# A change to a kernel

A Trainium2 kernel in raw Bass. Each change is traced through the code before it is run; then its result is given, and at the end why.

## The inputs

From the reference program:

~~~python
D_MODEL = 2048
BATCH = 1
SEQ = 512
DEPTH = 1
DEC_BATCH = 8
DEC_SEQ = 8
PAST_LEN = 1024
PAGE_SIZE = 128
N_HEADS = 8
HEAD_DIM = 64
V_DIM = 2 * HEAD_DIM
QK_COLS = N_HEADS * 2 * HEAD_DIM
ATTN_WIDTH = N_HEADS * V_DIM
Q_BLOCK = 128
SUBLN_EPS = 1e-5
MASK_VALUE = -1e30
POOL_WINDOWS = (2, 4, 8, 16)
N_POOL_GROUPS = len(POOL_WINDOWS)
POOL_WIDTH = D_MODEL // 2
POOL_GROUP_DIM = POOL_WIDTH // N_POOL_GROUPS
POOL_STATE = max(POOL_WINDOWS) - 1
N_BRANCHES = 2
GATE_COLS = N_BRANCHES * D_MODEL
IN_COLS = 2 * QK_COLS + ATTN_WIDTH + POOL_WIDTH + GATE_COLS
PEER_HEADS = 8
PEER_KEYS = 128
PEER_EXPERTS = PEER_KEYS * PEER_KEYS
PEER_HALF = 128
PEER_QDIM = 2 * PEER_HALF
PEER_TOPK = 16
PEER_BLOCK = 128
NORM_EPS = 1e-6
kernel_name = "diffattn_pool_peer_hybrid_step"
~~~

The reference program's inputs, by name, type and shape:

~~~text
x_prompt: float32 [1, 512, 2048]
x_sample: float32 [8, 8, 2048]
cache_k: float32 [1, 80, 128, 8, 2, 64]
cache_v: float32 [1, 80, 128, 8, 128]
state_pool: float32 [1, 8, 15, 1024]
page_table: int32 [8, 8]
norm1_g: float32 [1, 2048]
w_in: float32 [1, 2048, 8192]
b_gate: float32 [1, 4096]
lambda_q1: float32 [1, 64]
lambda_k1: float32 [1, 64]
lambda_q2: float32 [1, 64]
lambda_k2: float32 [1, 64]
subln_g: float32 [1, 128]
w_attn_branch: float32 [1, 1024, 2048]
pool_w: float32 [1, 4, 256, 256]
pool_scale: float32 [1, 1024]
w_pool_branch: float32 [1, 1024, 2048]
w_out: float32 [1, 2048, 2048]
norm2_g: float32 [1, 2048]
w_peer_q: float32 [1, 2048, 2048]
peer_sub_keys: float32 [1, 8, 2, 128, 128]
peer_u: float32 [1, 16384, 2048]
peer_v: float32 [1, 16384, 2048]
norm_f_g: float32 [2048]
~~~

## The kernel

This version passes the check below. Parts that the changes do not touch are left out, as marked.

~~~python
import math
import numpy as np
import concourse.bass as bass
from concourse import mybir
from contextlib import ExitStack
F = mybir.dt.float32
R = mybir.dt.float32r
I32 = mybir.dt.int32
U32 = mybir.dt.uint32
ALU = mybir.AluOpType
ACT = mybir.ActivationFunctionType
AX = mybir.AxisListType
P = 128
D = 2048
KD = D // P
SEQ, DB, DT = 512, 8, 8
NS = DB * DT
T = SEQ + NS
TH = T // 2
TB = 5
# ... lines 21 to 24 left out
PH, PK, TOPK = 8, 128, 16
# ... lines 26 to 28 left out
T_Q, T_K, T_V, T_P, T_G = 0, 8, 16, 24, 32
N_IN = 64
N_BR, N_OUT, N_PQ = 16, 16, 16
G_BR = N_IN
G_OUT = G_BR + N_BR
G_PQ = G_OUT + N_OUT
# ... lines 35 to 41 stand in the diff
def hybrid_step(nc, x_prompt, x_sample, cache_k, cache_v, state_pool, page_table, norm1_g, w_in, b_gate,
                lambda_q1, lambda_k1, lambda_q2, lambda_k2, subln_g, w_attn_branch, pool_w, pool_scale,
                w_pool_branch, w_out, norm2_g, w_peer_q, peer_sub_keys, peer_u, peer_v, norm_f_g,
                y_prompt, y_sample, k_prompt, v_prompt, pool_prompt, k_sample, v_sample, pool_sample):
    ctx = ExitStack()
    with ctx:
        ctx.enter_context(nc.allow_non_contiguous_dma("columns of gains and biases"))
        BASE = (nc.sbuf_base + 63) // 64 * 64
        U = KD * T * 4
        A_ACT, A_MAIN = 0, 2 * U
        A_RING = 3 * U
        A_CONST = A_RING + 6 * KD * P * 4
        A_X = A_CONST + 4352
        class Region:
            def __init__(self, at, end):
                self.at, self.end = BASE + at, BASE + end
            def __call__(self, name, shape, dt=F):
                size = int(np.prod(shape[1:])) * 4
                t = nc.alloc_sbuf_tensor_at(name, shape, dt, offset=self.at)
                self.at += (size + 31) // 32 * 32
                assert self.at <= self.end, (name, self.at - self.end)
                return t
        END = nc.sbuf_usable_end // 32 * 32 - BASE
# ... lines 65 to 67 left out
        main = Region(A_MAIN, A_RING)("main", [P, KD, T])
        r = Region(A_RING, A_CONST)
        w_raw = [r(f"w_raw{s}", [P, KD, P]) for s in range(2)]
        w_hi = [r(f"w_hi{s}", [P, KD, P], R) for s in range(2)]
        w_lo = [r(f"w_lo{s}", [P, KD, P], R) for s in range(2)]
# ... lines 73 to 77 left out
        iota_f = r("iota_f", [P, P])
# ... lines 79 to 92 left out
        tmp = r("tmp", [P, 2, T])
# ... lines 94 to 124 left out
        pw = Region(A_MAIN + U // 2, A_RING)("pw", [P, 2, 256])
        r = Region(A_X, END)
        r("tmp__", [P, 3, T])
        back = r("back", [P, 4, T])
        mtmp = r("mtmp", [P, 2, T])
        r = Region(A_X, END)
        r("tmp___", [P, 2, T])
        iaT = r("iaT", [P, T])
        ibT = r("ibT", [P, T])
# ... lines 134 to 146 stand in the diff
        tp = r("tp", [P, PH, TOPK], U32)
# ... lines 148 to 161 stand in the diff
        r = Region(A_RING, A_CONST)
        v_raw = [r(f"v_raw{s}", [P, D]) for s in range(2)]
        wx_hi = [r(f"wx_hi{s}", [P, T], R) for s in range(4)]
        wx_lo = [r(f"wx_lo{s}", [P, T], R) for s in range(4)]
        r = Region(A_X, END)
        a_back = [r(f"a_back{s}", [P, T]) for s in range(2)]
        g_back = [r(f"g_back{s}", [P, T // GB, GB]) for s in range(2)]
        wx = [r(f"wx{s}", [P, T]) for s in range(2)]
        y_rows = Region(A_ACT, A_MAIN)("y_rows", [P, TB, D])
        pair = [ctx.enter_context(nc.psum_tensor(f"pair{i}", [P, 2, 512], F)) for i in range(4)]
        def halves(n):
            return pair[n][:, :, 0:TH]
# ... lines 174 to 179 stand in the diff
        ck = cache_k.rearrange("l n s h c d -> (l n s) (h c d)")
        cv = cache_v.rearrange("l n s h e -> (l n s) (h e)")
        u_tiles = peer_u.rearrange("l (i j) d -> (l i) j d", j=PK)
        v_tiles = peer_v.rearrange("l (i j) d -> (l i) j d", j=PK)
        def sem(name):
            return ctx.enter_context(nc.semaphore(name))
        const_in = sem("const_in")
        pool_const = sem("pool_const")
        vec_const = sem("vec_const")
        lam_exp, lam_dots = sem("lam_exp"), sem("lam_dots")
        chain = sem("chain")
        x_loaded = [sem(f"x_loaded{s}") for s in range(2)]
        xt_mm, xt_ev_act, xt_ev_dve = sem("xt_mm"), sem("xt_ev_act"), sem("xt_ev_dve")
        xT_saved = sem("xT_saved")
        raw_in = [sem(f"raw_in{s}") for s in range(2)]
        hi_done, lo_done, tile_done = sem("hi_done"), sem("lo_done"), sem("tile_done")
        out_act, out_dve = sem("out_act"), sem("out_dve")
        nat_mm, nat_ev = sem("nat_mm"), sem("nat_ev")
        k_out, v_out = sem("k_out"), sem("v_out")
        gate_out = [sem(f"gate_out{s}") for s in range(2)]
        pool_in, pool_t_mm, pool_t_ev = sem("pool_in"), sem("pool_t_mm"), sem("pool_t_ev")
        pool_d = sem("pool_d")
        pool_out = sem("pool_out")
        pw_in, pw_mm, pw_val, pw_hi, pw_ev = (sem(n) for n in ("pw_in", "pw_mm", "pw_val", "pw_hi", "pw_ev"))
        pa_s, pa_max, pa_exp, pa_a, pa_tmm, pa_tev, pa_o, pa_oev = (
            sem(n) for n in ("pa_s", "pa_max", "pa_exp", "pa_a", "pa_tmm", "pa_tev", "pa_o", "pa_oev"))
        kp_in = [sem(f"kp_in{s}") for s in range(K_RING)]
        vp_in = [sem(f"vp_in{s}") for s in range(PAGES)]
        sa_qd, sa_tmm, sa_tev_a, sa_tev_d, sa_s, sa_max, sa_exp, sa_p, sa_ptmm, sa_cp, sa_aT, sa_o, sa_oev = (
            sem(n) for n in ("sa_qd", "sa_tmm", "sa_tev_a", "sa_tev_d", "sa_s", "sa_max", "sa_exp", "sa_p",
                             "sa_ptmm", "sa_cp", "sa_aT", "sa_o", "sa_oev"))
        NORMS = ("n1", "sub", "n2", "nf")
        sq_done, sq_used, n_var, n_sqrt, n_val, n_hi, n_lo = (
            {k: sem(f"{n}_{k}") for k in NORMS} for n in ("sq_done", "sq_used", "n_var", "n_sqrt", "n_val", "n_hi", "n_lo"))
        back_in = [sem(f"back_in{s}") for s in range(2)]
        merged_sum, mg_hi, mg_lo = sem("merged_sum"), sem("mg_hi"), sem("mg_lo")
        rows_in = sem("rows_in")
        sk_in = [sem(f"sk_in{s}") for s in range(2)]
        sk_tmm, sk_tev, q_evd, sc_mm, sc_ev, top_done = (
# ... lines 219 to 226 stand in the diff
        v_in = [sem(f"v_in{s}") for s in range(2)]
        ag_in = [sem(f"ag_in{s}") for s in range(2)]
        v_hid, v_lod, wx_val, wx_hid, wx_lod, vt_done, acc_ps, acc_done = (
            sem(n) for n in ("v_hid", "v_lod", "wx_val", "wx_hid", "wx_lod", "vt_done", "acc_ps", "acc_done"))
        yt_mm, yt_ev, y_out = sem("yt_mm"), sem("yt_ev"), sem("y_out")
# ... lines 232 to 234 left out
        def ring_source(g):
            if g < G_BR:
                return [(w_in[0, :, g * P:(g + 1) * P].rearrange("(k p) c -> p k c", p=P), 0, KD)]
            if g < G_OUT:
                c = slice((g - G_BR) * P, (g - G_BR + 1) * P)
# ... lines 240 to 253 left out
        def split_waits_norm(eng, key, done):
            eng.wait_ge(n_hi[key], done)
            eng.wait_ge(n_lo[key], done)
        @block.sync
        def _(sp):
            for s in range(2):
                sp.dma_start(x_in[:, s, :], x_prompt[0, s * P:(s + 1) * P, :]).then_inc(x_loaded[s], 16)
            def load_tile(g):
                if g >= 2:
                    sp.wait_ge(lo_done, g - 1)
                for src, k0, n in ring_source(g):
                    sp.dma_start(w_raw[g % 2][:, k0:k0 + n, :], src).then_inc(raw_in[g % 2], 16)
            for i, v in enumerate((lambda_q1, lambda_k1, lambda_q2, lambda_k2)):
                sp.dma_start(lam_raw[:, i, :], v.broadcast_to([P, HD])).then_inc(const_in, 16)
            for dst, src in ((g1c, norm1_g), (g2c, norm2_g), (gfc, norm_f_g), (subgc, subln_g),
                             (pscale_c, pool_scale), (bgate_c, b_gate)):
                sp.dma_start(dst[:, :], col_view(src, P)).then_inc(const_in, 16)
            sp.dma_start(page_i[:, :], page_table.rearrange("b g -> (b g)").unsqueeze(0)
                         .broadcast_to([P, DB * PAGES])).then_inc(const_in, 16)
            load_tile(0)
            load_tile(1)
            for tb in range(2, TB):
                sp.wait_ge(xt_mm, tb - 1)
                src = x_prompt[0, tb * P:(tb + 1) * P, :] if tb < 4 else x_sample.rearrange("b t d -> (b t) d")
# ... lines 278 to 292 stand in the diff
                    return ap[:, m, :] if isinstance(m, int) else ap[:, bass.ds(m, 1), :].rearrange("p a d -> p (a d)")
                sp.dma_start(v_raw[s][:, :], one(v_tiles, n)).then_inc(v_in[s], 16)
                sp.dma_start(a_back[s][:, :], one(gelu_dram.rearrange("j i t -> i j t"), n)).then_inc(ag_in[s], 16)
                g = gmat_dram.rearrange("b i j t -> i b j t")
                g = g[:, :, n, :] if isinstance(n, int) else g[:, :, bass.ds(n, 1), :].rearrange("i b j t -> i b (j t)")
                sp.dma_start(g_back[s][:, :, :], g).then_inc(ag_in[s], 16)
            sp.wait_ge(a_done, N_U)
            for s in range(2):
# ... lines 301 to 306 stand in the diff
                load_v(i, i)
            with sp.Fori(1, N_U // 4) as q:
                for i in range(4):
                    sp.wait_ge(v_lod, q * 4 + (i - 1))
                    sp.wait_ge(wx_val, q * 4 + (i - 1))
                    load_v(q * 4 + i, i)
            sp.wait_ge(yt_ev, 2 * KD)
            sp.dma_start(y_prompt[0].rearrange("(b p) d -> p b d", p=P), y_rows[:, 0:4, :]).then_inc(y_out, 16)
            sp.dma_start(y_sample.rearrange("b t d -> (b t) d"), y_rows[0:NS, 4, :]).then_inc(y_out, 16)
            sp.wait_ge(y_out, 32)
        @block.gpsimd
        def _(pool):
# ... lines 319 to 332 left out
            pool.wait_ge(xt_ev_act, TB)
            pool.wait_ge(xt_ev_dve, TB)
            pool.dma_start(xT_dram.rearrange("k p t -> p k t"), main[:, :, :]).then_inc(xT_saved, 16)
# ... lines 336 to 344 left out
            for n in range(32):
                pool.wait_ge(out_act, 8 + n + 1)
                pool.dma_start(gate_dram[n], tmp[:, n % 2, :]).then_inc(gate_out[n % 2], 16)
# ... lines 348 to 390 left out
                else:
                    pool.wait_ge(out_dve, 24 + m - 1)
                pool.dma_start(back[:, m % 2, :], xT_dram[m]).then_inc(back_in[m % 2], 16)
            pool.wait_ge(out_dve, 24 + N_OUT)
            for t in range(N_PQ):
# ... lines 396 to 420 stand in the diff
                    pool.wait_ge(wx_lod, n - 1)
                pool.wait_ge(ag_in[s], 32 * (i // 2) + (n - i) * 16 + 32)
                g.tensor_tensor(wx[s][:, :], a_back[s][:, :], g_back[s][:, :, :].rearrange("p b t -> p (b t)"),
                                ALU.mult).then_inc(wx_val, 1)
                pool.wait_ge(v_hid, n + 1)
                g.tensor_tensor(v_lo[i][:, :], v_raw[s][:, :], v_hi[i][:, :].bitcast(F), ALU.subtract).then_inc(v_lod, 1)
            for i in range(4):
                value_tile(i, i, True)
            with pool.Fori(1, N_U // 4) as q:
# ... lines 430 to 434 left out
        def _(act):
# ... lines 436 to 441 left out
            def split_hi(g):
# ... lines 443 to 445 left out
                a.copy(w_hi[g % 2][:, :, :], w_raw[g % 2][:, :, :]).then_inc(hi_done, 1)
# ... lines 447 to 449 left out
            a.activation(lam_v[:, 2:4], lam_v[:, 0:2], ACT.Exp).then_inc(lam_exp, 1)
            def squares(key, k0, n, first=0):
                for i in range(n):
# ... lines 453 to 455 left out
                    a.activation(tmp[:, c % 2, :], main[:, k0 + i, :], ACT.Square).then_inc(sq_done[key], 1)
# ... lines 457 to 459 left out
            def norm_hi(key, dst, c):
                act.wait_ge(n_val[key], c + 1)
                a.copy(act_hi[:, dst, :], tmp[:, c % 2, :]).then_inc(n_hi[key], 1)
            act.wait_ge(xt_ev_act, TB)
            act.wait_ge(xt_ev_dve, TB)
# ... lines 465 to 468 left out
            for t in range(N_IN):
                act.wait_ge(tile_done, t + 1)
                split_hi(t + 2)
                if T_K <= t - 2 < T_P:
                    i = t - 2 - T_K
                    act.wait_ge(nat_mm, i + 1)
                    if i == 0:
                        act.wait_ge(xt_mm, TB)
                    if i < 8:
                        if i:
                            act.wait_ge(k_out, 32 * i)
                        dst, c = k_stage, 0
                    else:
                        dst, c = v_nat, (i - 8) * P
                    a.copy(dst[:, 0:4, c:c + P], pair[2][:, 0, :].rearrange("p (b c) -> p b c", c=P)).then_inc(nat_ev, 1)
# ... lines 484 to 552 left out
            for h in range(H):
                if h + 1 < H:
                    act.wait_ge(sq_used["sub"], h + 1)
                    act.wait_ge(n_lo["sub"], h) if h else None
                root("sub", h + 1)
                norm_hi("sub", h, h)
                if h + 1 < H:
                    act.wait_ge(n_lo["sub"], h + 1)
                    squares("sub", h + 1, 1, first=h + 1)
            for i in range(8):
                act.wait_ge(pw_mm, i + 1)
                if i < 2:
                    split = None
                    act.wait_ge(n_lo["sub"], H)
                else:
                    act.wait_ge(pw_ev, i - 1)
                a.mul(as_halves(tmp[:, i % 2, :]), halves(i % 2), pscale_c[:, i:i + 1]).then_inc(pw_val, 1)
                act.wait_ge(pw_val, i + 1)
                a.copy(act_hi[:, 8 + i, :], tmp[:, i % 2, :]).then_inc(pw_hi, 1)
# ... lines 572 to 574 left out
            for k in range(KD):
                act.wait_ge(merged_sum, k + 1)
                a.copy(act_hi[:, k, :], main[:, k, :]).then_inc(mg_hi, 1)
# ... lines 578 to 585 left out
            def take_scores(t):
# ... lines 587 to 590 left out
                a.copy(s_ev[:, t % 2, 0:4, :], ps[:, 0, :].rearrange("p (b k) -> p b k", k=P)).then_inc(sc_ev, 1)
                a.copy(s_ev[0:NS, t % 2, 4, :], ps[0:NS, 1, 0:P]).then_inc(sc_ev, 1)
            for t in range(N_PQ):
                act.wait_ge(tile_done, G_PQ + t + 1)
                if G_PQ + t + 2 < G_U:
                    split_hi(G_PQ + t + 2)
                act.wait_ge(sk_tmm, t + 1)
                if t >= 2:
                    act.wait_ge(sc_mm, t - 1)
                a.copy(skT[:, t % 2, :], pair[2 + t % 2][:, 1, P:2 * P]).then_inc(sk_tev, 1)
# ... lines 601 to 644 stand in the diff
                if not first:
                    act.wait_ge(acc_ps, (n - i) * 8 + 16 * (i // 2) - 16)
                a.copy(v_hi[i][:, :], v_raw[s][:, :]).then_inc(v_hid, 1)
                act.wait_ge(wx_val, n + 1)
                a.copy(wx_hi[i][:, :], wx[s][:, :]).then_inc(wx_hid, 1)
            for i in range(4):
                value_high(i, i, True)
            with act.Fori(1, N_U // 4) as q:
                for i in range(4):
                    value_high(q * 4 + i, i, False)
            act.wait_ge(acc_done, N_U // 2 * KD)
            squares("nf", 0, KD)
            root("nf", 1)
            for k in range(KD):
# ... lines 659 to 661 left out
                a.copy(y_rows[:, 0:4, c], ps[:, 0, :].rearrange("p (b c) -> p b c", c=P)).then_inc(yt_ev, 1)
                a.copy(y_rows[0:NS, 4, c], ps[0:NS, 1, 0:P]).then_inc(yt_ev, 1)
        @block.vector
        def _(dve):
            v = nc.vector
            count = [0]
            def link(*ops):
                for op in ops:
                    op.then_inc(chain, 1)
                count[0] += len(ops)
                dve.wait_ge(chain, count[0])
# ... lines 673 to 680 left out
            v.tensor_scalar(mask_new[:, :], iota_f[:, 0:120], col_f[:, 3:4], NEG, ALU.is_gt, ALU.mult).then_inc(vec_const, 1)
# ... lines 682 to 685 left out
            v.tensor_scalar(page_rows[:, :], page_i[:, :], float(P), col_f[:, 0:1], ALU.mult, ALU.add).then_inc(vec_const, 1)
# ... lines 687 to 853 left out
            for i in range(8):
                dve.wait_ge(pw_hi, i + 1)
                v.tensor_sub(act_lo[:, 8 + i, :], tmp[:, i % 2, :], act_hi[:, 8 + i, :].bitcast(F)).then_inc(pw_ev, 1)
            dve.wait_ge(pw_ev, 8)
            for d in range(N_BR):
# ... lines 859 to 866 left out
                v.tensor_add(main[:, d, :], mtmp[:, 0, :], mtmp[:, 1, :]).then_inc(merged_sum, 1)
            for k in range(KD):
                dve.wait_ge(mg_hi, k + 1)
                v.tensor_sub(act_lo[:, k, :], main[:, k, :], act_hi[:, k, :].bitcast(F)).then_inc(mg_lo, 1)
            dve.wait_ge(mg_lo, KD)
            for m in range(N_OUT):
# ... lines 873 to 875 left out
                v.tensor_add(as_halves(main[:, m, :]), halves(m % 2), as_halves(back[:, m % 2, :])).then_inc(out_dve, 1)
            norm_all("n2", g2c, NORM_EPS)
            def best(t):
                dve.wait_ge(sc_ev, 2 * (t + 1))
# ... lines 880 to 882 left out
                link(*[v.max_index(out=si[0:w, tb, t, 0:8], in_max=sv[0:w, tb, t, 0:8], in_values=s_ev[0:w, s, tb, :]) for tb, w in rows])
                link(*[v.match_replace(out=s_ev[0:w, s, tb, :], in_to_replace=sv[0:w, tb, t, 0:8],
                                       in_values=s_ev[0:w, s, tb, :], imm_value=-3e38) for tb, w in rows])
                link(*[v.max(out=sv[0:w, tb, t, 8:16], in_=s_ev[0:w, s, tb, :]) for tb, w in rows])
                for tb, w in rows:
                    op = v.max_index(out=si[0:w, tb, t, 8:16], in_max=sv[0:w, tb, t, 8:16], in_values=s_ev[0:w, s, tb, :])
                op.then_inc(top_done, 1)
            for t in range(N_PQ):
                dve.wait_ge(tile_done, G_PQ + t + 1)
                if G_PQ + t + 2 < G_U:
                    split_lo(G_PQ + t + 2)
                if t >= 2:
                    dve.wait_ge(sc_mm, t - 1)
                v.tensor_copy(as_halves(q_ev[:, t % 2, :]), halves(t % 2)).then_inc(q_evd, 1)
                if t:
# ... lines 898 to 905 stand in the diff
                     v.tensor_tensor(cand[0:w].rearrange("p h (a b) -> p h a b", b=TOPK),
# ... lines 907 to 986 stand in the diff
                if k >= 2:
                    dve.wait_ge(yt_mm, k - 1)
                v.scalar_tensor_tensor(tmp[:, k % 2, :], main[:, k, :], gfc[:, k:k + 1], rstd[:, :], ALU.mult, ALU.mult).then_inc(n_val["nf"], 1)
        @block.tensor
        def _(pe):
            m_ = nc.tensor.matmul
            def tr(out, in_):
                n = in_.shape[0]
                return nc.tensor.transpose(out, in_, ident[0:n, 0:n])
            pe.wait_ge(pool_const, 7)
            for tb in range(TB):
# ... lines 998 to 1001 left out
                w = tokens(tb)
                for k in range(KD):
                    ps = pair[2 * (tb % 2) + k // 8]
                    i = tr(ps[:, k // 4 % 2, (k % 4) * P:(k % 4) * P + w], x_in[0:w, tb % 2, k * P:(k + 1) * P])
                i.then_inc(xt_mm, 1)
            def sum_squares(key, c0, n, ps):
                for i in range(n):
                    pe.wait_ge(sq_done[key], c0 + i + 1)
                    for hf in range(2):
# ... lines 1011 to 1017 stand in the diff
                        wait(k)
# ... lines 1019 to 1025 stand in the diff
            sum_squares("n1", 0, KD, 0)
            def to_rows(i):
                if i < 8:
                    pe.wait_ge(out_dve, i + 1)
                    src = main[:, 8 + i, :]
                else:
                    pe.wait_ge(out_dve, i + 1)
                    src = tmp[:, i % 2, :]
                if i:
                    pe.wait_ge(nat_ev, 2 * i)
                for tb in range(TB):
                    w = tokens(tb)
                    op = tr(pair[2][0:w, tb // 4, (tb % 4) * P:(tb % 4 + 1) * P], src[:, tb * P:tb * P + w])
                op.then_inc(nat_mm, 1)
            for t in range(N_IN):
                pe.wait_ge(lo_done, t + 1)
# ... lines 1042 to 1045 left out
                tile(w_hi[t % 2], w_lo[t % 2], t % 2,
                     wait=(lambda k: pe.wait_ge(n_lo["n1"], k + 1)) if t == 0 else None).then_inc(tile_done, 1)
# ... lines 1048 to 1168 left out
            for d in range(N_BR):
                g = G_BR + d
                pe.wait_ge(lo_done, g + 1)
# ... lines 1172 to 1175 left out
                tile(w_hi[g % 2], w_lo[g % 2], o + 1, range(8, 16)).then_inc(tile_done, 1)
            for t in range(N_OUT):
                g = G_OUT + t
                pe.wait_ge(lo_done, g + 1)
                if t >= 2:
                    pe.wait_ge(out_dve, 24 + t - 1)
                tile(w_hi[g % 2], w_lo[g % 2], t % 2,
                     wait=(lambda k: pe.wait_ge(mg_lo, k + 1)) if t == 0 else None).then_inc(tile_done, 1)
            pe.wait_ge(out_dve, 24 + N_OUT)
            sum_squares("n2", 0, KD, 0)
            pe.wait_ge(n_var["n2"], 1)
            def key_scores(t):
                pe.wait_ge(q_evd, t + 1)
                pe.wait_ge(sk_tev, t + 1)
                if t >= 2:
                    pe.wait_ge(sc_ev, 2 * (t - 1))
                for tb in range(TB):
                    w = tokens(tb)
                    op = m_(pair[2 + t % 2][0:w, tb // 4, (tb % 4) * P:(tb % 4 + 1) * P],
                            q_ev[:, t % 2, tb * P:tb * P + w], skT[:, t % 2, :], start=True, stop=True)
                op.then_inc(sc_mm, 1)
            for t in range(N_PQ):
                g = G_PQ + t
                pe.wait_ge(lo_done, g + 1)
                if t >= 2:
                    pe.wait_ge(q_evd, t - 1)
                tile(w_hi[g % 2], w_lo[g % 2], t % 2,
                     wait=(lambda k: pe.wait_ge(n_lo["n2"], k + 1)) if t == 0 else None).then_inc(tile_done, 1)
                pe.wait_ge(sk_in[t % 2], 16 * (t // 2 + 1))
                if t >= 2:
                    pe.wait_ge(sc_ev, 2 * (t - 1))
                tr(pair[2 + t % 2][:, 1, P:2 * P], sk_raw[:, t % 2, :]).then_inc(sk_tmm, 1)
# ... lines 1208 to 1262 stand in the diff
                for d in range(KD):
                    if not first or d >= 4:
                        pe.wait_ge(acc_done, at + (d - 3))
                    c = slice(d * P, (d + 1) * P)
                    terms = [(w[m], x[m]) for m in (i, i + 1) for w, x in ((v_hi, wx_hi), (v_hi, wx_lo), (v_lo, wx_hi))]
                    for j, (w, x) in enumerate(terms):
                        for hf in range(2):
                            op = m_(pair[d % 4][:, hf, 0:TH], w[:, c], x[:, hf * TH:(hf + 1) * TH],
# ... lines 1271 to 1274 left out
            with pe.Fori(1, N_U // 4) as q:
                value_sums(q * 4, 0, q * 32, False)
                value_sums(q * 4 + 2, 2, q * 32 + 16, False)
            pe.wait_ge(acc_done, N_U // 2 * KD)
# ... lines 1279 to 1308 left out
~~~

## The check

Each version is built for the chip and then run in the instruction-level simulator with its race detector on. The run must end, and the outputs must be finite and agree with the reference within bounds. A version can fail by a data race, a semaphore race, a deadlock, NaN or inf, wrong values, a read of memory that it has not written, or a refusal by the build. The simulator fills memory that was never written with NaN and refuses most reads of bytes that still belong to an earlier tile.

## Change 1, to the kernel above

~~~diff
--- before.py
+++ after.py
@@ -35,7 +35,10 @@
 G_U = G_PQ + N_PQ
 N_W = G_U
 N_U = PK
-NTOK_G = 16
+NTOK_G = 8
+SEL_TILES = 6
+G_FIRST = SEL_TILES * TB
+N_G = T // NTOK_G
 GB = 64
 def tokens(tb):
     return P if tb < TB - 1 else NS
@@ -134,13 +137,14 @@
         gT = r("gT", [P, T])
         gTh = r("gTh", [P, T], R)
         x2 = r.at - BASE
+        sv = r("sv", [P, TB, 16, 16])
+        si = r("si", [P, TB, 16, 16], U32)
         q_ev = r("q_ev", [P, 2, T])
         sk_raw = r("sk_raw", [P, 2, P])
         skT = r("skT", [P, 2, P])
         s_ev = r("s_ev", [P, 2, TB, PK])
-        sv = r("sv", [P, TB, 16, 16])
-        si = r("si", [P, TB, 16, 16], U32)
-        r = Region(A_RING, A_CONST)
+        r = Region(x2, END)
+        r("keep_sv", [P, 2, TB, 16, 16])
         si_f = r("si_f", [P, 16, 16])
         cand = r("cand", [P, PH, 256])
         ts = r("ts", [P, PH, TOPK])
@@ -148,14 +152,13 @@
         tpa = r("tpa", [P, 2, PH * TOPK], U32)
         tpf = r("tpf", [P, 2, PH * TOPK])
         oh = r("oh", [P, PH * TOPK, 16])
-        ohv = r("ohv", [P, PH * TOPK, 16])
         sel = r("sel", [P, 3, PH * TOPK])
         ssum = r("ssum", [P, 2, PH])
-        r = Region(A_RING, A_CONST)
+        r = Region(x2, END)
         oi = [r(f"oi{s}", [P, NTOK_G, PK], R) for s in range(2)]
         jh = [r(f"jh{s}", [P, NTOK_G, PK], R) for s in range(2)]
         jl = [r(f"jl{s}", [P, NTOK_G, PK], R) for s in range(2)]
-        gmat = Region(x2, END)("gmat", [P, PK, GB])
+        gmat = Region(A_MAIN, A_RING)("gmat", [P, PK, GB])
         r = Region(A_ACT, A_MAIN)
         v_hi = [r(f"v_hi{s}", [P, D], R) for s in range(4)]
         v_lo = [r(f"v_lo{s}", [P, D], R) for s in range(4)]
@@ -174,6 +177,7 @@
         def as_halves(t):
             return t.rearrange("p (a t) -> p a t", a=2)
         xT_dram = nc.dram_tensor("xT_dram", [KD, P, T], F).ap()
+        hT_dram = nc.dram_tensor("hT_dram", [KD, P, T], F).ap()
         gate_dram = nc.dram_tensor("gate_dram", [32, P, T], F).ap()
         gmat_dram = nc.dram_tensor("gmat_dram", [T // GB, P, PK, GB], F).ap()
         gelu_dram = nc.dram_tensor("gelu_dram", [N_U, P, T], F).ap()
@@ -219,8 +223,8 @@
             sem(n) for n in ("sk_tmm", "sk_tev", "q_evd", "sc_mm", "sc_ev", "top_done"))
         gx_in, gx_exp, sel_done, sel_tmm, sel_tev, idx_done = (
             sem(n) for n in ("gx_in", "gx_exp", "sel_done", "sel_tmm", "sel_tev", "idx_done"))
-        oh_v, oh_p, gm_mm, gm_ev, gm_ev_d, gm_out = (
-            sem(n) for n in ("oh_v", "oh_p", "gm_mm", "gm_ev", "gm_ev_d", "gm_out"))
+        hT_saved, hT_back = sem("hT_saved"), sem("hT_back")
+        oh_v, gm_mm, gm_ev, gm_out = (sem(n) for n in ("oh_v", "gm_mm", "gm_ev", "gm_out"))
         u_in = [sem(f"u_in{s}") for s in range(2)]
         u_tmm, u_hi, u_lo, a_done, a_gelu = (sem(n) for n in ("u_tmm", "u_hi", "u_lo", "a_done", "a_gelu"))
         a_out = [sem(f"a_out{s}") for s in range(2)]
@@ -278,15 +282,28 @@
                 sp.dma_start(x_in[0:tokens(tb), tb % 2, :], src).then_inc(x_loaded[tb % 2], 16)
             for g in range(2, G_U):
                 load_tile(g)
-            sp.wait_ge(gm_mm, T // NTOK_G)
-            for s in range(2):
-                sp.dma_start(w_raw[s][:, :, :].rearrange("p k c -> p (k c)"), u_tiles[:, s, :]).then_inc(u_in[s], 16)
-            with sp.Fori(1, N_U // 2) as hh:
+            def load_u(n, s):
+                src = u_tiles[:, n, :] if isinstance(n, int) else u_tiles[:, bass.ds(n, 1), :].rearrange("p a d -> p (a d)")
+                sp.dma_start(w_raw[s][:, :, :].rearrange("p k c -> p (k c)"), src).then_inc(u_in[s], 16)
+            def store_gelu(n, s):
+                sp.wait_ge(a_gelu, n + 1)
+                dst = gelu_dram[n] if isinstance(n, int) else gelu_dram[bass.ds(n, 1)].rearrange("a p t -> p (a t)")
+                sp.dma_start(dst, tmp[:, s, :]).then_inc(a_out[s], 16)
+            sp.wait_ge(lo_done, N_W)
+            load_u(0, 0)
+            load_u(1, 1)
+            for n in range(2, 4):
+                sp.wait_ge(u_tmm, 2 * (n - 1))
+                load_u(n, n % 2)
+                if n == 3:
+                    store_gelu(0, 0)
+            with sp.Fori(2, N_U // 2) as hh:
                 for s in range(2):
-                    sp.wait_ge(u_tmm, hh * 2 + (s - 1))
-                    sp.dma_start(w_raw[s][:, :, :].rearrange("p k c -> p (k c)"),
-                                 u_tiles[:, bass.ds(hh * 2 + s, 1), :].rearrange("p a d -> p (a d)")
-                                 ).then_inc(u_in[s], 16)
+                    sp.wait_ge(u_tmm, hh * 4 + 2 * (s - 1))
+                    load_u(hh * 2 + s, s)
+                    store_gelu(hh * 2 + (s - 3), 1 - s)
+            for n in range(N_U - 3, N_U):
+                store_gelu(n, n % 2)
             def load_v(n, i):
                 s = i % 2
                 def one(ap, m):
@@ -301,6 +318,9 @@
                 sp.wait_ge(a_out[s], 16 * N_U // 2)
             sp.wait_ge(gm_out, 16 * (T // GB))
             for i in range(4):
+                if i == 2:
+                    sp.wait_ge(hT_saved, 16)
+                    sp.dma_start(main[:, :, :], hT_dram.rearrange("k p t -> p k t")).then_inc(hT_back, 16)
                 if i >= 2:
                     sp.wait_ge(v_lod, i - 1)
                     sp.wait_ge(wx_val, i - 1)
@@ -396,25 +416,11 @@
                 if t >= 2:
                     pool.wait_ge(sk_tmm, t - 1)
                 pool.dma_start(sk_raw[:, t % 2, :], peer_sub_keys[0, t // 2, t % 2]).then_inc(sk_in[t % 2], 16)
-            pool.wait_ge(idx_done, 1)
-            for q in range(T // NTOK_G):
-                if q >= 2:
-                    pool.wait_ge(gm_mm, q - 1)
-                for n in range(NTOK_G):
-                    t = q * NTOK_G + n
-                    i = g.tensor_scalar(jl[q % 2][:, n, :], iota_f[:, :], ibT[:, t:t + 1], gT[:, t:t + 1],
-                                        ALU.is_equal, ALU.mult)
-                i.then_inc(oh_p, 1)
-                if (q + 1) % (GB // NTOK_G) == 0:
-                    b = q // (GB // NTOK_G)
-                    pool.wait_ge(gm_ev, q + 1)
-                    pool.wait_ge(gm_ev_d, q + 1)
-                    pool.dma_start(gmat_dram[b], gmat[:, :, :]).then_inc(gm_out, 16)
-            with pool.Fori(0, N_U // 2) as hh:
-                for s in range(2):
-                    pool.wait_ge(a_gelu, hh * 2 + (s + 1))
-                    pool.dma_start(gelu_dram[bass.ds(hh * 2 + s, 1)].rearrange("a p t -> p (a t)"),
-                                   tmp[:, s, :]).then_inc(a_out[s], 16)
+            pool.wait_ge(n_lo["n2"], KD)
+            pool.dma_start(hT_dram.rearrange("k p t -> p k t"), main[:, :, :]).then_inc(hT_saved, 16)
+            for b in range(T // GB):
+                pool.wait_ge(gm_ev, (b + 1) * (GB // NTOK_G))
+                pool.dma_start(gmat_dram[b], gmat[:, :, :]).then_inc(gm_out, 16)
             def value_tile(n, i, first):
                 s = i % 2
                 if not first or i >= 2:
@@ -601,44 +607,61 @@
                 if t:
                     take_scores(t - 1)
             take_scores(N_PQ - 1)
-            for tb in range(TB):
-                w = tokens(tb)
-                act.wait_ge(gx_in, tb + 1)
-                a.activation(sel[0:w, 2, :], sel[0:w, 2, :], ACT.Exp).then_inc(gx_exp, 1)
-                act.wait_ge(sel_tmm, tb + 1)
-                for i, dst in enumerate((iaT, ibT, gT)):
-                    a.copy(dst[:, tb * P:tb * P + w], pair[0][:, 0, i * P:i * P + w]).then_inc(sel_tev, 1)
-            for q in range(T // NTOK_G):
-                act.wait_ge(gm_mm, q + 1)
-                if q % 4 == 0 and q:
-                    act.wait_ge(gm_out, 16 * (q // 4))
-                t0 = q % 4 * NTOK_G
-                a.copy(gmat[:, :, t0:t0 + 8],
-                       pair[2 * (q % 2)][:, :, :].rearrange("p a (t j) -> p j (a t)", j=PK)).then_inc(gm_ev, 1)
-            def u_high(n, s, first):
-                act.wait_ge(u_tmm, n + 1)
-                if not first:
-                    act.wait_ge(a_done, n - 1)
+            def u_high(n, s, first=False):
                 for i in range(2):
+                    act.wait_ge(u_tmm, n * 2 + (i + 1))
+                    if i == 0 and not first:
+                        act.wait_ge(a_done, n - 1)
                     a.copy(w_hi[s][:, 8 * i:8 * i + 8, :],
-                           pair[2 + i][:, :, :].rearrange("p a (k e) -> p (a k) e", e=P)).then_inc(u_hi, 1)
-            def gelu(n, s, first):
+                           pair[2][:, :, :].rearrange("p a (k e) -> p (a k) e", e=P)).then_inc(u_hi, 1)
+            def gelu(n, s, first=False):
                 act.wait_ge(a_done, n + 1)
                 if not first:
                     act.wait_ge(a_out[s], (n - s) * 8)
                 a.activation(as_halves(tmp[:, s, :]), halves(s), ACT.Gelu).then_inc(a_gelu, 1)
+            def gate_exp(tb):
+                w = tokens(tb)
+                act.wait_ge(gx_in, tb + 1)
+                a.activation(sel[0:w, 2, :], sel[0:w, 2, :], ACT.Exp).then_inc(gx_exp, 1)
+            def take_selected(tb):
+                w = tokens(tb)
+                act.wait_ge(sel_tmm, tb + 1)
+                for i, dst in enumerate((iaT, ibT, gT)):
+                    a.copy(dst[:, tb * P:tb * P + w], pair[3][:, 0, i * P:i * P + w]).then_inc(sel_tev, 1)
+            def take_gates(g, t0):
+                act.wait_ge(gm_mm, g + 1)
+                at = slice(t0, t0 + NTOK_G) if isinstance(t0, int) else bass.ds(t0, NTOK_G)
+                a.copy(gmat[:, :, at], pair[3][:, :, :].rearrange("p a (t j) -> p j (a t)", j=PK)).then_inc(gm_ev, 1)
             u_high(0, 0, True)
-            u_high(1, 1, True)
-            gelu(0, 0, True)
-            u_high(2, 0, False)
-            gelu(1, 1, True)
-            with act.Fori(1, N_U // 2 - 1) as hh:
+            for n in range(G_FIRST):
+                u_high(n + 1, (n + 1) % 2, n == 0)
+                gelu(n, n % 2, n < 2)
+                tb, i = divmod(n, SEL_TILES)
+                if i == SEL_TILES - 1:
+                    gate_exp(tb)
+                if tb and i == 1:
+                    take_selected(tb - 1)
+            take_selected(TB - 1)
+            act.wait_ge(hT_saved, 16)
+            def gate_block(blk, first=False):
+                for i in range(GB // NTOK_G):
+                    n = blk * 8 + (G_FIRST + i)
+                    u_high(n + 1, (i + 1) % 2)
+                    gelu(n, i % 2)
+                    if i == 0 and not first:
+                        act.wait_ge(gm_out, blk * 16)
+                    take_gates(blk * 8 + i, i * NTOK_G)
+            gate_block(0, True)
+            with act.Fori(1, T // GB) as blk:
+                gate_block(blk)
+            with act.Fori(0, (N_U - G_FIRST - N_G) // 2 - 1) as hh:
                 for s in range(2):
-                    u_high(hh * 2 + (s + 1), 1 - s, False)
-                    gelu(hh * 2 + s, s, False)
-            u_high(N_U - 1, 1, False)
-            gelu(N_U - 2, 0, False)
-            gelu(N_U - 1, 1, False)
+                    n = hh * 2 + (G_FIRST + N_G + s)
+                    u_high(n + 1, 1 - s)
+                    gelu(n, s)
+            u_high(N_U - 1, 1)
+            gelu(N_U - 2, 0)
+            gelu(N_U - 1, 1)
             def value_high(n, i, first):
                 s = i % 2
                 act.wait_ge(v_in[s], 16 * (i // 2) + (n - i) * 8 + 16)
@@ -898,8 +921,13 @@
                     best(t - 1)
             best(N_PQ - 1)
             dve.wait_ge(top_done, N_PQ)
-            for tb in range(TB):
-                w = tokens(tb)
+            def u_low(n, s, halves_=range(2)):
+                for i in halves_:
+                    dve.wait_ge(u_hi, n * 2 + (i + 1))
+                    v.tensor_sub(w_lo[s][:, 8 * i:8 * i + 8, :],
+                                 pair[2][:, :, :].rearrange("p a (k e) -> p (a k) e", e=P),
+                                 w_hi[s][:, 8 * i:8 * i + 8, :].bitcast(F)).then_inc(u_lo, 1)
+            def sel_sums(tb, w):
                 svh = sv[0:w, tb, :, :].rearrange("p (h c) a -> p h c a", c=2)
                 full = [w, PH, TOPK, TOPK]
                 link(v.tensor_copy(si_f[0:w], si[0:w, tb, :, :]),
@@ -907,80 +935,103 @@
                                      svh[:, :, 0, :].unsqueeze(3).broadcast_to(full),
                                      svh[:, :, 1, :].unsqueeze(2).broadcast_to(full), ALU.add))
                 link(*[v.max(out=ts[0:w, h, 0:8], in_=cand[0:w, h, :]) for h in range(PH)])
+            def sel_first(tb, w):
                 link(*[v.max_index(out=tp[0:w, h, 0:8], in_max=ts[0:w, h, 0:8], in_values=cand[0:w, h, :]) for h in range(PH)])
                 link(*[v.match_replace(out=cand[0:w, h, :], in_to_replace=ts[0:w, h, 0:8], in_values=cand[0:w, h, :],
                                        imm_value=-3e38) for h in range(PH)])
+            def sel_second(tb, w):
                 link(*[v.max(out=ts[0:w, h, 8:16], in_=cand[0:w, h, :]) for h in range(PH)])
                 link(*[v.max_index(out=tp[0:w, h, 8:16], in_max=ts[0:w, h, 8:16], in_values=cand[0:w, h, :]) for h in range(PH)])
                 tpw = tp[0:w].rearrange("p h k -> p (h k)")
                 link(v.tensor_single_scalar(tpa[0:w, 0, :], tpw, 4, ALU.logical_shift_right),
                      v.tensor_single_scalar(tpa[0:w, 1, :], tpw, 15, ALU.bitwise_and))
                 link(v.tensor_copy(tpf[0:w], tpa[0:w]))
-                for c in range(2):
-                    link(v.tensor_tensor(oh[0:w], tpf[0:w, c, :].unsqueeze(2).broadcast_to([w, PH * TOPK, 16]),
-                                         iota_f[0:w, 0:16].unsqueeze(1).broadcast_to([w, PH * TOPK, 16]), ALU.is_equal))
-                    sih = si_f[0:w].rearrange("p (h c) a -> p h c a", c=2)[:, :, c, :]
-                    link(v.tensor_tensor(ohv[0:w].rearrange("p (h k) a -> p h k a", k=TOPK),
-                                         oh[0:w].rearrange("p (h k) a -> p h k a", k=TOPK),
-                                         sih.unsqueeze(2).broadcast_to(full), ALU.mult))
-                    if c == 0 and tb:
-                        dve.wait_ge(sel_tmm, tb)
-                    link(v.tensor_reduce(out=sel[0:w, c, :], in_=ohv[0:w], axis=AX.X, op=ALU.add))
+            def sel_key(tb, w, c):
+                full = [w, PH, TOPK, TOPK]
+                link(v.tensor_tensor(oh[0:w], tpf[0:w, c, :].unsqueeze(2).broadcast_to([w, PH * TOPK, 16]),
+                                     iota_f[0:w, 0:16].unsqueeze(1).broadcast_to([w, PH * TOPK, 16]), ALU.is_equal))
+                ohk = oh[0:w].rearrange("p (h k) a -> p h k a", k=TOPK)
+                sih = si_f[0:w].rearrange("p (h c) a -> p h c a", c=2)[:, :, c, :]
+                link(v.tensor_tensor(ohk, ohk, sih.unsqueeze(2).broadcast_to(full), ALU.mult))
+                if c == 0 and tb:
+                    dve.wait_ge(sel_tmm, tb)
+                link(v.tensor_reduce(out=sel[0:w, c, :], in_=oh[0:w], axis=AX.X, op=ALU.add))
+            def sel_gate_in(tb, w):
+                v.tensor_tensor(sel[0:w, 2, :].rearrange("p (h k) -> p h k", k=TOPK), ts[0:w],
+                                ts[0:w, :, 0:1].broadcast_to([w, PH, TOPK]), ALU.subtract).then_inc(gx_in, 1)
+            def sel_gate_out(tb, w):
                 sel2 = sel[0:w, 2, :].rearrange("p (h k) -> p h k", k=TOPK)
-                v.tensor_tensor(sel2, ts[0:w], ts[0:w, :, 0:1].broadcast_to([w, PH, TOPK]), ALU.subtract).then_inc(gx_in, 1)
                 dve.wait_ge(gx_exp, tb + 1)
                 link(v.tensor_reduce(out=ssum[0:w, 0, :], in_=sel2, axis=AX.X, op=ALU.add))
                 link(v.reciprocal(ssum[0:w, 1, :], ssum[0:w, 0, :]))
                 v.tensor_tensor(sel2, sel2, ssum[0:w, 1, :].unsqueeze(2).broadcast_to([w, PH, TOPK]), ALU.mult).then_inc(sel_done, 1)
+            u_low(0, 0)
+            for tb in range(TB):
+                w = tokens(tb)
+                n = SEL_TILES * tb + 1
+                sel_sums(tb, w)
+                u_low(n, 1)
+                sel_first(tb, w)
+                u_low(n + 1, 0)
+                sel_second(tb, w)
+                u_low(n + 2, 1)
+                sel_key(tb, w, 0)
+                u_low(n + 3, 0)
+                sel_key(tb, w, 1)
+                sel_gate_in(tb, w)
+                u_low(n + 4, 1)
+                u_low(n + 5, 0)
+                sel_gate_out(tb, w)
             dve.wait_ge(sel_tev, 3 * TB)
             link(v.tensor_copy(gTh[:, :], gT[:, :]))
-            v.tensor_sub(gT[:, :], gT[:, :], gTh[:, :].bitcast(F)).then_inc(idx_done, 1)
-            dve.wait_ge(idx_done, 1)
-            def take_g(q):
-                dve.wait_ge(gm_mm, q + 1)
-                if q % 4 == 0 and q:
-                    dve.wait_ge(gm_out, 16 * (q // 4))
-                t0 = q % 4 * NTOK_G + 8
-                v.tensor_copy(gmat[:, :, t0:t0 + 8],
-                              pair[2 * (q % 2) + 1][:, :, :].rearrange("p a (t j) -> p j (a t)", j=PK)).then_inc(gm_ev_d, 1)
-            for q in range(T // NTOK_G):
-                if q >= 2:
-                    dve.wait_ge(gm_mm, q - 1)
-                for n in range(NTOK_G):
-                    t = q * NTOK_G + n
-                    v.tensor_scalar(oi[q % 2][:, n, :], iota_f[:, :], iaT[:, t:t + 1], None, ALU.is_equal)
-                    i = v.tensor_scalar(jh[q % 2][:, n, :], iota_f[:, :], ibT[:, t:t + 1], gTh[:, t:t + 1].bitcast(F),
-                                        ALU.is_equal, ALU.mult)
-                i.then_inc(oh_v, 1)
-                if q:
-                    take_g(q - 1)
-            take_g(T // NTOK_G - 1)
-            def u_low(n, s):
-                for i in range(2):
-                    dve.wait_ge(u_hi, n * 2 + (i + 1))
-                    v.tensor_sub(w_lo[s][:, 8 * i:8 * i + 8, :],
-                                 pair[2 + i][:, :, :].rearrange("p a (k e) -> p (a k) e", e=P),
-                                 w_hi[s][:, 8 * i:8 * i + 8, :].bitcast(F)).then_inc(u_lo, 1)
-            with dve.Fori(0, N_U // 2) as hh:
+            link(v.tensor_sub(gT[:, :], gT[:, :], gTh[:, :].bitcast(F)))
+            def one_hots(g, s, t0, part, first=False):
+                if part == 0 and not first:
+                    dve.wait_ge(gm_mm, g - 1)
+                for n in range(part * 4, part * 4 + 4):
+                    def col(x):
+                        return x[:, t0 + n:t0 + n + 1] if isinstance(t0, int) else x[:, bass.ds(t0 + n, 1)]
+                    v.tensor_scalar(oi[s][:, n, :], iota_f[:, :], col(iaT), None, ALU.is_equal)
+                    v.tensor_scalar(jh[s][:, n, :], iota_f[:, :], col(ibT), col(gTh[:, :].bitcast(F)), ALU.is_equal, ALU.mult)
+                    op = v.tensor_scalar(jl[s][:, n, :], iota_f[:, :], col(ibT), col(gT), ALU.is_equal, ALU.mult)
+                if part == 1:
+                    op.then_inc(oh_v, 1)
+            for g in range(2):
+                for part in range(2):
+                    one_hots(g, g, g * NTOK_G, part, True)
+                    u_low(G_FIRST + 1 + g, (1 + g) % 2, [part])
+            with dve.Fori(1, N_G // 2) as gg:
                 for s in range(2):
-                    u_low(hh * 2 + s, s)
+                    for part in range(2):
+                        one_hots(gg * 2 + s, s, gg * (2 * NTOK_G) + s * NTOK_G, part)
+                        u_low(gg * 2 + (G_FIRST + 1 + s), 1 - s, [part])
+            with dve.Fori(0, (N_U - G_FIRST - N_G) // 2 - 1) as hh:
+                for s in range(2):
+                    u_low(hh * 2 + (G_FIRST + N_G + 1 + s), 1 - s)
+            u_low(N_U - 1, 1)
             def value_pair(n, i, first):
                 for m in range(2):
                     dve.wait_ge(wx_hid, n + (m + 1))
                     v.tensor_sub(wx_lo[i + m][:, :], wx[(i + m) % 2][:, :], wx_hi[i + m][:, :].bitcast(F)).then_inc(wx_lod, 1)
-            def take_sums(at):
-                for d in range(KD):
+            def take_sums(at, ds):
+                for d in ds:
                     dve.wait_ge(acc_ps, at + (d + 1))
                     v.tensor_add(as_halves(main[:, d, :]), halves(d % 4), as_halves(main[:, d, :])).then_inc(acc_done, 1)
+            FRONT, BACK = range(12), range(12, KD)
             value_pair(0, 0, True)
+            dve.wait_ge(hT_back, 16)
+            take_sums(0, FRONT)
             value_pair(2, 2, True)
-            take_sums(0)
+            take_sums(0, BACK)
+            take_sums(16, FRONT)
             with dve.Fori(1, N_U // 4) as q:
                 value_pair(q * 4, 0, False)
-                take_sums(q * 32 - 16)
+                take_sums(q * 32 - 16, BACK)
+                take_sums(q * 32, FRONT)
                 value_pair(q * 4 + 2, 2, False)
-                take_sums(q * 32)
-            take_sums(N_U // 2 * KD - KD)
+                take_sums(q * 32, BACK)
+                take_sums(q * 32 + 16, FRONT)
+            take_sums(N_U // 2 * KD - KD, BACK)
             variance("nf", KD, 0, D, NORM_EPS)
             inverse("nf", 1)
             for k in range(KD):
@@ -1011,7 +1062,7 @@
                         op = m_(pair[ps][:, hf, 0:TH], ones[:, :], tmp[:, (c0 + i) % 2, hf * TH:(hf + 1) * TH],
                                 start=(i == 0), stop=(i == n - 1))
                     op.then_inc(sq_used[key], 1)
-            def tile(whi, wlo, out, ks=range(KD), wait=None):
+            def tile(whi, wlo, out, ks=range(KD), wait=None, starts=True, ends=True):
                 ks = list(ks)
                 for k in ks:
                     if wait:
@@ -1019,7 +1070,7 @@
                     for i, (w, x) in enumerate(((whi, act_hi), (whi, act_lo), (wlo, act_hi))):
                         for hf in range(2):
                             op = m_(pair[out][:, hf, 0:TH], w[:, k, :], x[:, k, hf * TH:(hf + 1) * TH],
-                                    start=(k == ks[0] and i == 0), stop=(k == ks[-1] and i == 2))
+                                    start=(starts and k == ks[0] and i == 0), stop=(ends and k == ks[-1] and i == 2))
                 return op
             pe.wait_ge(xt_ev_act, TB)
             pe.wait_ge(xt_ev_dve, TB)
@@ -1208,55 +1259,76 @@
                 if t:
                     key_scores(t - 1)
             key_scores(N_PQ - 1)
-            pe.wait_ge(q_evd, N_PQ)
-            for tb in range(TB):
+            def turn_u(n, s, i, first=False):
+                if i == 0:
+                    pe.wait_ge(u_in[s], (n - s) * 8 + 16)
+                if not first:
+                    pe.wait_ge(u_lo, n * 2 + i)
+                raw = w_raw[s][:, :, :].rearrange("p k c -> p (k c)")
+                for k in range(8):
+                    op = tr(pair[2][:, k // 4, (k % 4) * P:(k % 4 + 1) * P], raw[:, (8 * i + k) * P:(8 * i + k + 1) * P])
+                op.then_inc(u_tmm, 1)
+            def expert_tile(n, s, first=False, last=False):
+                pe.wait_ge(u_lo, n * 2 + 2)
+                if not first:
+                    pe.wait_ge(a_gelu, n - 1)
+                if not last:
+                    turn_u(n + 1, 1 - s, 0)
+                tile(w_hi[s], w_lo[s], s, range(8), ends=False)
+                if not last:
+                    turn_u(n + 1, 1 - s, 1)
+                tile(w_hi[s], w_lo[s], s, range(8, KD), starts=False).then_inc(a_done, 1)
+            def turn_selected(tb):
                 w = tokens(tb)
                 pe.wait_ge(sel_done, tb + 1)
                 if tb:
                     pe.wait_ge(sel_tev, 3 * tb)
+                else:
+                    pe.wait_ge(sc_ev, 2 * N_PQ)
                 for i in range(3):
-                    op = tr(pair[0][:, 0, i * P:i * P + w], sel[0:w, i, :])
+                    op = tr(pair[3][:, 0, i * P:i * P + w], sel[0:w, i, :])
                 op.then_inc(sel_tmm, 1)
+            def gate_matrix(g, s, first=False):
+                pe.wait_ge(oh_v, g + 1)
+                if not first:
+                    pe.wait_ge(gm_ev, g)
+                for n in range(NTOK_G):
+                    out = pair[3][:, n // 4, (n % 4) * PK:(n % 4 + 1) * PK]
+                    m_(out, oi[s][:, n, :], jh[s][:, n, :], start=True, stop=False)
+                    op = m_(out, oi[s][:, n, :], jl[s][:, n, :], start=False, stop=True)
+                op.then_inc(gm_mm, 1)
+            pe.wait_ge(sc_ev, 2 * N_PQ)
+            pe.wait_ge(q_evd, N_PQ)
+            turn_u(0, 0, 0, True)
+            turn_u(0, 0, 1)
+            for n in range(2):
+                expert_tile(n, n, True)
+            with pe.Fori(1, SEL_TILES // 2) as hh:
+                for s in range(2):
+                    expert_tile(hh * 2 + s, s)
+            for tb in range(1, TB):
+                for s in range(2):
+                    expert_tile(tb * SEL_TILES + s, s)
+                turn_selected(tb - 1)
+                with pe.Fori(tb * SEL_TILES // 2 + 1, (tb + 1) * SEL_TILES // 2) as hh:
+                    for s in range(2):
+                        expert_tile(hh * 2 + s, s)
+            turn_selected(TB - 1)
             pe.wait_ge(sel_tev, 3 * TB)
-            for q in range(T // NTOK_G):
-                pe.wait_ge(oh_v, q + 1)
-                pe.wait_ge(oh_p, q + 1)
-                if q >= 2:
-                    pe.wait_ge(gm_ev, q - 1)
-                    pe.wait_ge(gm_ev_d, q - 1)
-                for n in range(NTOK_G):
-                    out = pair[2 * (q % 2) + n // 8][:, n // 4 % 2, (n % 4) * PK:(n % 4 + 1) * PK]
-                    m_(out, oi[q % 2][:, n, :], jh[q % 2][:, n, :], start=True, stop=False)
-                    op = m_(out, oi[q % 2][:, n, :], jl[q % 2][:, n, :], start=False, stop=True)
-                op.then_inc(gm_mm, 1)
-            pe.wait_ge(gm_ev, T // NTOK_G)
-            pe.wait_ge(gm_ev_d, T // NTOK_G)
-            def turn_u(n, s, first):
-                pe.wait_ge(u_in[s], (n - s) * 8 + 16)
-                if not first:
-                    pe.wait_ge(u_lo, n * 2)
-                raw = w_raw[s][:, :, :].rearrange("p k c -> p (k c)")
-                for k in range(KD):
-                    op = tr(pair[2 + k // 8][:, k // 4 % 2, (k % 4) * P:(k % 4 + 1) * P], raw[:, k * P:(k + 1) * P])
-                op.then_inc(u_tmm, 1)
-            def expert_tile(n, s, first):
-                pe.wait_ge(u_lo, n * 2 + 2)
-                if not first:
-                    pe.wait_ge(a_gelu, n - 1)
-                tile(w_hi[s], w_lo[s], s).then_inc(a_done, 1)
-            turn_u(0, 0, True)
-            turn_u(1, 1, False)
-            expert_tile(0, 0, True)
-            turn_u(2, 0, False)
-            expert_tile(1, 1, True)
-            with pe.Fori(1, N_U // 2 - 1) as hh:
+            for s in range(2):
+                expert_tile(G_FIRST + s, s)
+                gate_matrix(s, s, s == 0)
+            with pe.Fori(1, N_G // 2) as gg:
                 for s in range(2):
-                    turn_u(hh * 2 + (s + 1), 1 - s, False)
-                    expert_tile(hh * 2 + s, s, False)
-            turn_u(N_U - 1, 1, False)
-            expert_tile(N_U - 2, 0, False)
-            expert_tile(N_U - 1, 1, False)
+                    expert_tile(gg * 2 + (G_FIRST + s), s)
+                    gate_matrix(gg * 2 + s, s)
+            with pe.Fori(0, (N_U - G_FIRST - N_G) // 2 - 1) as hh:
+                for s in range(2):
+                    expert_tile(hh * 2 + (G_FIRST + N_G + s), s)
+            expert_tile(N_U - 2, 0)
+            expert_tile(N_U - 1, 1, last=True)
             pe.wait_ge(a_gelu, N_U)
+            pe.wait_ge(gm_ev, N_G)
             def value_sums(n, i, at, first):
                 pe.wait_ge(v_lod, n + 2)
                 pe.wait_ge(wx_lod, n + 2)
~~~

### Trace

1. Hunks in order.
- Constants: NTOK_G 8, SEL_TILES 6, G_FIRST 30, N_G 72.
- Layout: sv, si move to x2; selection scratch and oi/jh/jl move to Region(x2, END); ohv dropped; gmat moves onto main's region.
- New hT_dram, hT_saved, hT_back; oh_p, gm_ev_d dropped.
- SP: load_u starts after lo_done; gelu stores move to SP; main reloaded.
- Pool: saves main; only stores gmat.
- ACT, DVE, PE: expert tiles interleaved with selection and gate matrices; u transposes use pair[2] in two halves, selection and gates use pair[3]; take_sums split into FRONT/BACK.

2. Space. sv and si are 5·16·16·4 = 5120 B each; keep_sv is 10240 B and covers both exactly. Scratch after it: 1024+8192+512+512+1024+1024+8192+1536+64 = 22080, total 32320 from x2. The q_ev group: 10240+4608+1024+1024+5120 = 22016, as before. oi/jh/jl: 6·4096 = 24576. The old gmat took 128·64·4 = 32768 from x2, so all three fit. gmat in main's region: 32768 ≤ U = 36864.

3. Is q_ev/sk_raw/skT/s_ev still live when the scratch overwrites it? sel_sums follows `dve.wait_ge(top_done, N_PQ)`; best(15) waited sc_ev 32, which follows sc_mm 16, the last PE read of q_ev and skT; sk_raw's transposes precede it through sk_tev. All readers are finished.

4. Do oi/jh/jl overwrite sv, si too early? one_hots follows `dve.wait_ge(sel_tev, 15)`, behind sel_tmm 5, behind sel_done 5, behind the linked chain. Each oi slot is written whole (n 0..7 over two parts) before oh_v fires. Slot reuse: g=2 waits gm_mm 1, g=71 waits gm_mm 70, the reader g−2. Closed by those waits.

5. gmat over main. Pool waits n_lo["n2"] 16, then saves main. ACT waits `hT_saved, 16` before take_gates. The norm_all body is left out; n_lo 16 is the end of that norm's chain. Reload: SP waits gm_out 144 (9 stores) and hT_saved, then writes main; DVE waits `hT_back, 16` before take_sums(0, FRONT). gmat reuse: blk 1 waits gm_out 16, blk 8 waits 128; one store is in flight at a time since store b+1 needs gm_ev (b+2)·8, after that wait.

6. u loads. `sp.wait_ge(lo_done, N_W)` covers split_lo's reads of w_raw; split_lo's body is left out, and load_tile uses the same semaphore for this purpose, with w_hi read by the lo step. load_u(2) waits u_tmm 2 (both halves of tile 0); n=3 waits 4; hh=2,s=0 waits 6 for n=4 (tile 2 done at 6); hh=63,s=1 waits 252 for n=127 (tile 125 done at 252). u_in: n=4,s=0 needs 48, the third load. Loads on one slot are separated by u_tmm, so no two share a count.

7. Gelu stores. store_gelu(0,0); hh=2: n=1 slot 1, n=2 slot 0; hh=63: 123, 124; tail 125..127: 64 per slot, 1024 = 16·N_U//2. gelu(n) waits a_out[s] (n−s)·8: n=2 needs 16 (store 0), n=127 needs 1008 (store 125). Deadlock question: SP loads u4, then waits a_gelu 2; gelu(1) needs a_done 2, needing u_lo 4 and turns of tile 2, loaded earlier. Loads run three ahead of stores, so no cycle. First gelu write of tmp follows a_done 1, behind n_lo["n2"] waits in the PQ tile.

8. pair[2] now holds each half in turn. turn_u(n,s,i) waits u_lo n·2+i: (0,1) waits 1, (1,0) waits 2, (127,1) waits 255. That u_low follows u_hi of the same half, so ACT and DVE never read the banks together and both finish before the overwrite. First turn: `pe.wait_ge(sc_ev, 2 * N_PQ)` covers take_scores; skT copies precede key_scores via sk_tev.

9. Does u_high(0,0,True) overwrite w_hi[0] while PE reads it? It waits u_tmm 1, a transpose issued after the last PQ tiles. The Trainium skill, TensorE: Matmul & The Clock Gate, states matmuls start and end in program order, and a transpose is a matmul; so tiles g=110, 111 are complete. u_high(1,1,True) waits u_tmm 3 likewise. Later: a_done n−1 for i=0; i=1 follows it on the same queue, and u_low inherits it through u_hi.

10. Split accumulation. tile(range(8), ends=False) starts the group in pair[s]; transposes between go to pair[2]; the second part has starts=False. The Trainium skill, PSUM — Partial Sum Buffer, says bits are cleared only in the output's bank, so pair[s] keeps its bits. Each hf has its own bank. pair[s] reuse waits a_gelu n−1; first use waits q_evd 16. In gate_matrix each start/stop pair closes before the next start in the bank, and data stays.

11. Interleave, selection. PE tiles 0..5, then 6, 7, turn_selected(0). ACT: gate_exp(0) after gelu(5), needing gx_in 1, issued after u_low(4); u_high(6) precedes it. DVE: u_low(5), u_low(6), sel_gate_out(0) waits gx_exp 1; gelu(5) needs a_done 6, needing turn (6,1), needing u_lo 13: issued before. tb=1: u_low(7), (8), (9) precede sel_key(1,0)'s wait sel_tmm 1. u_low(9) half 0 needs turn (9,0), inside expert_tile(8), after turn_selected(0), which needs only sel_done 1. expert_tile(7) needs u_low(8), which precedes the wait. take_selected(0) at n=7 waits sel_tmm 1, after u_high(8) and gelu(7). Last: tile 29, turn_selected(4) needs sel_done 5 (after u_low(30), gate_exp(4) after gelu(29)); take_selected(4) follows. No cycle. sel rows 0..2 are rewritten after sel_tmm tb; Exp reads after gx_in.

12. Interleave, gates. DVE one_hots(g) part 0, u_low(31+g) half 0, part 1 (oh_v), half 1. PE expert_tile(30+g) turns 31+g; half 1 needs u_lo half 0, which needs gm_mm g−1, issued earlier. ACT order: u_high(31+g), gelu(30+g), take_gates(g). gate_matrix(g) waits gm_ev g, from take_gates(g−1). Slots: ACT (i+1)%2 for n+1=31+i is 1 at i=0; DVE g=2: tile 33, slot 1. g=71: tile 102. Tail loop 12 trips: PE 102..125, ACT/DVE highs 103..126, then 127. pair[3] first gate write follows `sel_tev, 15`; value sums follow `gm_ev, N_G`.

13. Values. acc_ps order d=0..15 per pair. DVE: pair 0, FRONT(0), value_pair(2), BACK(0), FRONT(16), value_pair(4), BACK(16), FRONT(32). value_pair(4) needs wx_hid 5,6; value_high(4,0) waits acc_ps 16 (32+0−16), reached once PE has acc_done 12: FRONT(0) done. value_sums(2) needs wx_lod 4, issued before BACK(0). wx_lo[0,1] overwrite follows acc_ps 16 through wx_hid. value_pair(6): value_high waits 32+16−16 = 32; FRONT(16) gave acc_done 28, and d=15 needs 16+12 = 28. Last BACK(1008) ends at 1024. value_pair(2) needs wx_val 3, after wx_lod 1 and load_v(2): free of acc_done.

14. Operands. In-place ohk multiply follows a link; register-offset pointer scalars and the gmat output are SBUF fp32, element aligned. Whether the builder accepts `bass.ds` on engine operands, and the added Fori loops' registers, is not shown; the Trainium skill does not say. v loads over w_raw follow a_done 128; the oi ring no longer lives there.

15. No certain fault was found. Riskiest new access: gmat over main, closed by `act.wait_ge(hT_saved, 16)` and `dve.wait_ge(hT_back, 16)`. Remaining risks are a build refusal of dynamic operands, or the detector objecting to an ordering in omitted lines. The version is expected to pass.

Verdict before the run: it passes the check (chance of passing: 66 in 100).

### Result

The version passed the check.

## Why change 1 passed

A near version deadlocked:

~~~text
DeadlockException: Deadlock detected!
simulate(): machine quiescent with 47 timeline(s) still parked — deadlock:
  core 0 I-1357: parked on SemWait { wait: SyncWait { sync_type: semaphore, id: 219, ant_name: Some("gm_ev"), wait_mode: sem_ge_imm, wait_value: Some(8), wait_reg: None }, receive_overhead_ns: 8 }
  core 0 I-21859: parked on SemWait { wait: SyncWait { sync_type: semaphore, id: 225, ant_name: Some("u_lo"), wait_mode: sem_ge_reg, wait_value: None, wait_reg: Some("PE_tmp_21856") }, receive_overhead_ns: 29 }
~~~

From that version to this one (the hunks that bear on the fault; 4 others are left out):

~~~diff
--- before.py
+++ after.py
@@ -1302,8 +1308,10 @@
                     expert_tile(hh * 2 + s, s)
             for tb in range(1, TB):
-                with pe.Fori(tb * SEL_TILES // 2, (tb + 1) * SEL_TILES // 2) as hh:
+                for s in range(2):
+                    expert_tile(tb * SEL_TILES + s, s)
+                turn_selected(tb - 1)
+                with pe.Fori(tb * SEL_TILES // 2 + 1, (tb + 1) * SEL_TILES // 2) as hh:
                     for s in range(2):
                         expert_tile(hh * 2 + s, s)
-                turn_selected(tb - 1)
             turn_selected(TB - 1)
             pe.wait_ge(sel_tev, 3 * TB)
~~~

The tightest place is the PE order in the selection phase. DVE issues u_low(7), u_low(8), u_low(9), then `sel_key(tb, w, 0)` waits `dve.wait_ge(sel_tmm, tb)` before u_low(10). PE must therefore issue `turn_selected(0)` without needing anything DVE issues after that wait. The passing order does this: `expert_tile(tb * SEL_TILES + s, s)` for tiles 6 and 7, then `turn_selected(tb - 1)`. Tile 7 needs u_lo up to 17, the last count from the first half of u_low(8), and the turn needs sel_done 1, issued before u_low(7).

The near version placed `turn_selected(tb - 1)` after the whole Fori over tiles 6 to 11. There PE gets no further than `turn_u(10, 0, 1)` in `expert_tile(9)`, which waits `pe.wait_ge(u_lo, n * 2 + i)` = 21. That count comes only from u_low(10), which sits behind the wait for sel_tmm 1. If the near version's ACT order is the one printed in the change (four hunks are left out), ACT is stuck earlier still: `take_selected(0)` waits for sel_tmm 1 before u_high(9), so u_lo stops at 18 and PE parks in `expert_tile(8)` on u_lo 19.

The message agrees: I-21859 is parked on u_lo with a PE register, likely this loop. I-1357 waits for gm_ev 8, which is Pool's first gmat store, a downstream victim. The rule comes from the code: a blocking wait holds up everything after it in that engine's stream. The cycle would hang a chip as well (not run).

The trace in hindsight. The forecast was right. Step 11 decided it: it placed turn_selected(0) after tiles 6 and 7 and checked that expert_tile(7) needs only u_low(8), issued before the sel_tmm wait.

Step 11 says turn_selected(0) "needs only sel_done 1"; it also waits `sc_ev, 2 * N_PQ` = 32, already met by then.

Steps 5 and 6 rested on the left-out norm_all and split_lo bodies, and step 13 on the left-out acc_ps increment.

The result settles step 14's doubt: the build accepts `bass.ds` engine operands and the added loops. The detector raised nothing on step 9's PE ordering.

To carry over. When two phases are interleaved across engines in raw Bass, list each engine's waits in stream order for the first mixed trip. Check that every increment awaited is issued before its producer blocks on something that the waiting engine issues later.
